# A change to a kernel

A Trainium2 kernel in Tile. Each change is traced through the code before it is run; then its result is given, and at the end why.

## The inputs

From the reference program:

~~~python
D_MODEL = 1024
BATCH = 1
SEQ = 256
DEPTH = 2
CTX_LEN = 256
GRID_W = 64
N_MIXERS = 2
ADA_CHUNKS = 6
NORM_EPS = 1e-6
HG_HEADS = 8
HG_DK = D_MODEL // HG_HEADS
HG_DV = D_MODEL // HG_HEADS
HG_CHUNK = 32
MLA_HEADS = 16
MLA_Q_LORA = 256
MLA_KV_LORA = 128
MLA_NOPE = 64
MLA_ROPE = 32
MLA_V = 64
MLA_QK = MLA_NOPE + MLA_ROPE
ROPE_THETA = 10000.0
Q_BLOCK = 128
MOE_GROUPS = 4
MOE_EXPERTS_PER_GROUP = 8
MOE_EXPERTS = MOE_GROUPS * MOE_EXPERTS_PER_GROUP
MOE_TOP_K = 2
MOE_FF = 512
MOE_BLOCK = 256
kernel_name = 'hybrid_hgrn2_mla_hmoe_dit'
_drawn_inputs = setup_inputs
def setup_inputs(seed: int = 0) -> dict:
    key = jax.random.key(seed)
    ks = jax.random.split(key, 25)
    n_hg = (DEPTH + 1) // 2
    n_mla = DEPTH // 2
    D = D_MODEL
    def nrm(k, shape, scale):
        return scale * jax.random.normal(k, shape, jnp.float32)
    return {
        'x': nrm(ks[0], (BATCH, SEQ, D), 1.0),
        'c': nrm(ks[1], (BATCH, D), 1.0),
        'ctx': nrm(ks[2], (BATCH, CTX_LEN, D), 1.0),
        'c_ctx': nrm(ks[3], (D,), 1.0),
        'ada_w': nrm(ks[4], (DEPTH, D, ADA_CHUNKS * D), 0.5 * D ** -0.5),
        'ada_b': nrm(ks[5], (DEPTH, ADA_CHUNKS * D), 0.02),
        'norm_mix_g': 1.0 + nrm(ks[6], (DEPTH, D), 0.02),
        'norm_ffn_g': 1.0 + nrm(ks[7], (DEPTH, D), 0.02),
        'hg_w_in': nrm(ks[8], (n_hg, D, 5 * D), D ** -0.5),
        'hg_lower_bounds': nrm(ks[9], (2, DEPTH + 1, D), 0.1),
        'hg_out_norm_g': 1.0 + nrm(ks[10], (n_hg, HG_DV), 0.02),
        'hg_w_out': nrm(ks[11], (n_hg, D, D), D ** -0.5),
        'mla_w_in': nrm(ks[12], (n_mla, D, MLA_Q_LORA + MLA_KV_LORA + MLA_ROPE), D ** -0.5),
        'mla_q_norm_g': 1.0 + nrm(ks[13], (n_mla, MLA_Q_LORA), 0.02),
        'mla_kv_norm_g': 1.0 + nrm(ks[14], (n_mla, MLA_KV_LORA), 0.02),
        'mla_w_qb': nrm(ks[15], (n_mla, MLA_Q_LORA, MLA_HEADS * MLA_QK), MLA_Q_LORA ** -0.5),
        'mla_w_kvb': nrm(ks[16], (n_mla, MLA_KV_LORA, MLA_HEADS * (MLA_NOPE + MLA_V)), MLA_KV_LORA ** -0.5),
        'mla_q_qknorm_g': 1.0 + nrm(ks[17], (n_mla, MLA_QK), 0.02),
        'mla_k_qknorm_g': 1.0 + nrm(ks[18], (n_mla, MLA_QK), 0.02),
        'mla_w_out': nrm(ks[19], (n_mla, MLA_HEADS * MLA_V, D), (MLA_HEADS * MLA_V) ** -0.5),
        'moe_w_group': nrm(ks[20], (DEPTH, D, MOE_GROUPS), D ** -0.5),
        'moe_w_expert': nrm(ks[21], (DEPTH, D, MOE_EXPERTS), D ** -0.5),
        'moe_w_gate': nrm(ks[22], (DEPTH, MOE_EXPERTS, D, MOE_FF), D ** -0.5),
        'moe_w_up': nrm(ks[23], (DEPTH, MOE_EXPERTS, D, MOE_FF), D ** -0.5),
        'moe_w_down': nrm(ks[24], (DEPTH, MOE_EXPERTS, MOE_FF, D), MOE_FF ** -0.5),
    }
def setup_inputs(seed=0):
    import zlib
    import numpy as np
    out = dict(_drawn_inputs(seed))
    spreads = {}
    factors = {'ctx': 2.773,
     'norm_mix_g': 6.807,
     'norm_ffn_g': 3.434,
     'hg_lower_bounds': 8.0,
     'hg_out_norm_g': 7.33,
     'mla_q_norm_g': 8.0,
     'mla_kv_norm_g': 8.0,
     'mla_q_qknorm_g': 8.0,
     'mla_k_qknorm_g': 8.0}
    for name, (base, spread) in spreads.items():
        noise = np.random.default_rng([zlib.crc32(name.encode()), seed]).standard_normal(out[name].shape)
        drawn = base * np.exp(spread * noise) if base else spread * noise
        out[name] = jnp.asarray(drawn.astype(out[name].dtype))
    for name, factor in factors.items():
        out[name] = (out[name] * factor).astype(out[name].dtype)
    return out
~~~

## The kernel

This version passes the check below. Parts that the changes do not touch are left out, as marked.

~~~python
from contextlib import ExitStack
import numpy as np
import concourse.bass as bass
import concourse.tile as tile
from concourse import mybir
from concourse.masks import make_identity
F32 = mybir.dt.float32
F32R = mybir.dt.float32r
F16 = mybir.dt.float16
BF16 = mybir.dt.bfloat16
I32 = mybir.dt.int32
U8 = mybir.dt.uint8
# ... lines 13 to 16 left out
DRAM = bass.MemoryType.DRAM
EPS = 1e-6
TABLE = "natural_log_exp_and_others"
D = 1024
T = 512
NH = 8
E = 32
CAP = 64
SM_SCALE = float(96 ** -0.5)
def prepare(inputs):
    a = {k: np.asarray(v) for k, v in inputs.items()}
    f = np.float32
    o = {}
    o["xall"] = np.concatenate([a["ctx"][0], a["x"][0]], axis=0)
    cc = np.stack([a["c"][0], a["c_ctx"]], axis=-1)
    o["cc"] = cc.reshape(8, 128, 2).transpose(1, 0, 2).reshape(128, 16)
    o["ada_w"] = a["ada_w"].reshape(2, 8, 128, 3, 2048).transpose(0, 3, 1, 2, 4).copy()
    o["ada_w"][0, 0] = a["ada_w"][0, :, 0:2048].reshape(8, 128, 2, 8, 128).transpose(3, 1, 0, 2, 4).reshape(8, 128, 2048)
    ab = np.zeros((2, 3, 4, 32, 512), f)
    ab[:, :, :, 0, :] = a["ada_b"].reshape(2, 3, 4, 512)
    ab[:, :, :, 1, :] = a["ada_b"].reshape(2, 3, 4, 512)
    o["ada_b"] = ab.reshape(2, 3, 128, 512)
    gf = np.zeros((2, 2, 32, 512), f)
    gf[:, :, 0, :] = a["norm_ffn_g"].reshape(2, 2, 512)
    gf[:, :, 1, :] = a["norm_ffn_g"].reshape(2, 2, 512)
    o["gffn"] = gf.reshape(2, 64, 512)
    cols = [a["norm_mix_g"].reshape(2, 8, 128).transpose(2, 0, 1).reshape(128, 16),
            a["hg_lower_bounds"].reshape(2, 3, 8, 128).transpose(3, 0, 1, 2).reshape(128, 48),
            a["hg_out_norm_g"].reshape(128, 1),
            a["mla_q_norm_g"].reshape(2, 128).T,
            a["mla_kv_norm_g"].reshape(128, 1),
            a["ada_b"][0, 0:2048].reshape(16, 128).T]
    o["cols"] = np.concatenate(cols, axis=1)
    w = a["hg_w_in"][0].reshape(8, 128, 5, 8, 128)
    wh = w[:, :, [1, 2, 0, 4]]
    o["hg_w"] = wh.transpose(3, 1, 2, 0, 4).reshape(8, 128, 4096)
    wv = a["hg_w_in"][0].reshape(8, 128, 5, 2, 512)[:, :, 3]
    o["hg_wv"] = wv.transpose(2, 1, 0, 3).reshape(2, 128, 4096)
    o["hg_wo"] = a["hg_w_out"][0].reshape(2, 4, 128, 1024).transpose(0, 2, 1, 3).reshape(2, 128, 4096)
    o["mla_wi"] = a["mla_w_in"][0].reshape(8, 128, 416).transpose(1, 0, 2)
    o["mla_wq"] = a["mla_w_qb"][0].reshape(2, 128, 1536).transpose(1, 0, 2)
    o["mla_wkv"] = a["mla_w_kvb"][0]
    o["mla_wo"] = a["mla_w_out"][0].reshape(2, 4, 128, 1024).transpose(0, 2, 1, 3).reshape(2, 128, 4096)
    o["qkg"] = np.concatenate([a["mla_q_qknorm_g"], a["mla_k_qknorm_g"]], axis=1)
    rows = np.repeat(np.arange(4), 64)
    colp = np.tile(np.arange(64), 4)
    inv = (f(10000.0) ** (-np.arange(0, 16, 2, dtype=f) / f(16))).astype(f)
    ang = np.stack([rows, colp], axis=-1).astype(f)[..., None] * inv
    cs = np.stack([np.cos(ang), np.sin(ang)], axis=0).astype(f).reshape(2, 2, 128, 1, 16)
    o["cs"] = np.repeat(cs, 4, axis=3).transpose(2, 0, 1, 3, 4).reshape(128, 256)
    rw = np.concatenate([a["moe_w_group"], a["moe_w_expert"]], axis=2)
# ... lines 68 to 74 stand in the diff
        self.ctx, self.tc, self.nc, self.I, self.out = ctx, tc, tc.nc, I, out
        self.dbg = dbg or {}
        self.slots = []
    def dump(self, name, ap):
        if name in self.dbg:
            self.nc.gpsimd.dma_start(self.dbg[name], ap)
    def setup(self):
        tc, nc, ctx, I = self.tc, self.nc, self.ctx, self.I
        nc.scalar.preload_act_table_set(TABLE)
        self.cp = cp = ctx.enter_context(tc.tile_pool(name="const", bufs=1))
        self.dp = ctx.enter_context(tc.tile_pool(name="dscr", bufs=1, space=DRAM))
        self.sp = ctx.enter_context(tc.tile_pool(name="small", bufs=2))
        self.ident = cp.tile([128, 128], F32, tag="ident", name="ident")
        make_identity(nc, self.ident)
        self.cols = cp.tile([128, 84], F32, tag="cols", name="cols")
        nc.scalar.dma_start(self.cols, I["cols"])
        nc.vector.tensor_scalar(self.cols[:, 76:84], self.cols[:, 76:84], 1.0, None, op0=ALU.add)
        self.cc = cp.tile([128, 16], F32, tag="cc", name="cc")
        nc.scalar.dma_start(self.cc, I["cc"])
        self.eps = cp.tile([128, 1], F32, tag="eps", name="eps")
        nc.vector.memset(self.eps, EPS)
        cS = self.cS = cp.tile([128, 8, 32], F32, tag="cS", name="cS")
        nc.vector.memset(cS, 0.0)
        sg = self.sp.tile([128, 16], F32, tag="sg16", name="sg16")
        self.sigmoid(sg, self.cc, -1)
        nc.vector.tensor_tensor(cS[:, :, 0:2], self.cc.rearrange("p (k v) -> p k v", v=2),
                                sg.rearrange("p (k v) -> p k v", v=2), op=ALU.mult)
        self.colA = [cp.tile([128, 8, 2], F32, tag=f"colA{l}", name=f"colA{l}") for l in range(2)]
        self.colB = [cp.tile([128, 8, 2], F32, tag=f"colB{l}", name=f"colB{l}") for l in range(2)]
        self.colAf = [cp.tile([128, 8, 2], F32, tag=f"colAf{l}", name=f"colAf{l}") for l in range(2)]
        self.colBf = [cp.tile([128, 8, 2], F32, tag=f"colBf{l}", name=f"colBf{l}") for l in range(2)]
        self.ada_d = [self.dp.tile([4, 2, 1024], F32, tag=f"adad{l}", name=f"adad{l}") for l in range(2)]
        self.iota = cp.tile([128, 512], F32, tag="iota", name="iota")
        with tc.tile_pool(name="iotap", bufs=1, reuse_waits="tile") as ip:
            iota_i = ip.tile([128, 512], I32, tag="iotai", name="iotai")
            nc.gpsimd.iota(iota_i, pattern=[[1, 512]], base=0, channel_multiplier=0)
            nc.vector.tensor_copy(self.iota, iota_i)
    def pst(self, tag, bufs=1):
        return self.ps.tile([128, 512], F32, tag=tag, name=tag, bufs=bufs)
    def mm(self):
        return self.pst("mm", 4)
    def sm(self):
        self.turn_sm += 1
        return self.pst(self.of_sm[self.turn_sm % len(self.of_sm)])
    def ac(self):
        self.turn_ac += 1
        return self.pst(self.of_ac[self.turn_ac % len(self.of_ac)])
    def banks(self, sm, ac):
        self.of_sm, self.of_ac, self.turn_sm, self.turn_ac = sm, ac, -1, -1
    def add_slots(self, st, name, n, side="left"):
        pool = st.enter_context(self.tc.tile_pool(name=name, bufs=1, side=side, reuse_waits="tile"))
        for _ in range(n):
            tag = f"w{len(self.slots)}"
            self.slots.append(pool.tile([128, 4096], F32, tag=tag, name=tag))
    def set_order(self, order):
        self.order, self.turn = order, 0
    def slot(self, i=None):
        if i is None:
# ... lines 133 to 135 left out
    def rstd(self, ss, n, w, tag):
        V, S = self.nc.vector, self.nc.scalar
# ... lines 138 to 140 left out
        V.tensor_scalar(m, ss, -0.5 / n, -0.5 * EPS, op0=ALU.mult, op1=ALU.add)
# ... lines 142 to 147 left out
        V.scalar_tensor_tensor(r, m, 1.5, r, op0=ALU.add, op1=ALU.mult)
# ... lines 149 to 155 left out
    def ada_first(self, j, ring):
        nc, I = self.nc, self.I
        w = ring.tile([128, 8, 256], F32, tag="aw", name="aw", bufs=4)
        nc.sync.dma_start(w.rearrange("p k n -> p (k n)"), I["ada_w"][0, 0, j])
        ps = self.ac()
# ... lines 161 to 165 left out
        pt = self.sm()
# ... lines 167 to 169 left out
        nc.vector.tensor_reduce(d, pt[:, 0:256].rearrange("p (z a r) -> p z r a", z=2, r=32)[:, :, 0:2, :], axis=AX.X, op=ALU.add)
        B, A = self.colB[0][:, j, :], self.colA[0][:, j, :]
        nc.vector.tensor_scalar(B, d[:, 0, :], self.cols[:, 68 + j:69 + j], None, op0=ALU.add)
        nc.vector.tensor_scalar(A, d[:, 1, :], self.cols[:, 76 + j:77 + j], self.cols[:, j:j + 1], op0=ALU.add, op1=ALU.mult)
    def ada_piece(self, l, g, k, ps, w, tmp):
        nc, I = self.nc, self.I
        nc.sync.dma_start(w, I["ada_w"][l, g, k])
# ... lines 177 to 184 left out
        (nc.scalar if l else nc.sync).dma_start(b, I["ada_b"][l, g])
        nc.vector.tensor_tensor(S, self.ada_ps, b, op=ALU.add)
        if g == 2:
            gf = gf[0:64]
            (nc.scalar if l else nc.sync).dma_start(gf, I["gffn"][l])
            nc.vector.scalar_tensor_tensor(S[0:64], S[0:64], 1.0, gf, op0=ALU.add, op1=ALU.mult)
        pt = self.sm()
# ... lines 192 to 196 left out
        if g == 0:
            col(self.colB[l], 0)
            gm = self.cols[:, l * 8:(l + 1) * 8].rearrange("p (a j) -> p a j", a=2)
            for v in range(2):
                nc.vector.scalar_tensor_tensor(self.colA[l][:, :, v].rearrange("p (a j) -> p a j", a=2), pv[:, 2:4, :, v],
                                               1.0, gm, op0=ALU.add, op1=ALU.mult)
# ... lines 203 to 219 left out
    def split(self, raw, pool, shape, bufs=3):
# ... lines 221 to 223 left out
        L = pool.tile(shape, F32R, tag="wL", name="wL", bufs=bufs)
        nc.vector.tensor_tensor(L, raw, H, op=ALU.subtract)
        return H, L
    def hgrn(self):
        tc, nc, I = self.tc, self.nc, self.I
        PE, V, S, G = nc.tensor, nc.vector, nc.scalar, nc.gpsimd
        with ExitStack() as left, ExitStack() as st:
# ... lines 231 to 237 left out
            def vstep(acc, k, H, L):
                c = slice(k % 2 * 512, k % 2 * 512 + 512)
                for tt in range(4):
                    ts = slice(tt * 128, tt * 128 + 128)
# ... lines 242 to 244 left out
            with tc.tile_pool(name="hin", bufs=1, side="right", reuse_waits="tile") as ip:
                ss = self.sp.tile([128, 4], F32, tag="ss", name="ss")
                xn = []
                for tt in range(4):
                    xi = ip.tile([128, 1024], F32, tag="xin", name="xin", bufs=4)
                    nc.sync.dma_start(xi, I["xall"][tt * 128:(tt + 1) * 128, :])
                    xn.append(xi)
                xT = ip.tile([128, 8, 512], F32, tag="xT", name="xT")
                for tt in range(4):
                    jk = xT[:, tt * 2:tt * 2 + 2, :].rearrange("p a b -> p (a b)")
# ... lines 255 to 257 left out
                def turn(k):
# ... lines 259 to 261 left out
                    (S.copy if k % 2 else V.tensor_copy)(xT[:, k, :], pt)
# ... lines 263 to 265 left out
                for k in range(8):
                    if k % 2 == 0:
                        c = slice(k * 512, k * 512 + 1024)
                        nc.sync.dma_start(raw[:, c], I["hg_wv"][0][:, c])
                    self.ada_first(k, ip)
                    h = ip.tile([128, 512], F32, tag="htmp", name="htmp", bufs=2)
                    for v in range(2):
                        c = slice(256 - 256 * v, 512 - 256 * v)
                        V.tensor_scalar(h[:, c], xT[:, k, c], self.colA[0][:, k, v:v + 1], self.colB[0][:, k, v:v + 1],
                                        op0=ALU.mult, op1=ALU.add)
# ... lines 276 to 280 left out
                for k in range(8):
                    if k % 2 == 0:
                        H, L = self.split(raw[:, k * 512:k * 512 + 1024], wp, [128, 1024])
                    vstep(acc, k, H, L)
            self.dump("hT", hH)
            cw = st.enter_context(tc.tile_pool(name="hgb", bufs=1, side="right", reuse_waits="tile"))
            m32 = cw.tile([128, 128], F32, tag="m32", name="m32")
            masks = []
            for d in range(2):
                sgn = 1 if d == 0 else -1
                nc.vector.memset(m32, 1.0)
                G.affine_select(out=m32, in_=m32, pattern=[[sgn, 128]], compare_op=ALU.is_ge, fill=0.0, base=0,
# ... lines 293 to 295 left out
                masks.append(m)
# ... lines 297 to 300 left out
            for b in scT:
                G.memset(b, 0.0)
# ... lines 303 to 314 left out
            V.tensor_tensor(om, e3[:, :, 1, :], e3[:, :, 2, :], op=ALU.add)
            V.tensor_tensor(mx, om, e3[:, :, 0, :], op=ALU.add)
# ... lines 317 to 325 left out
            def ada_some(n):
                for _ in range(n):
                    self.ada_piece(*ada_todo.pop(0), self.mm, aring.tile([128, 2048], F32, tag="aw", name="aw", bufs=2),
                                   lambda: [hp.tile([128, 512], F32, tag="adx", name=f"ad{t}", bufs=4) for t in "bsg"])
            def vproj(i, V4):
                acc_ = acc
                if i:
                    acc_, raw = [self.mm() for _ in range(4)], self.slot()
                    nc.sync.dma_start(raw, I["hg_wv"][i])
                    for q in range(4):
                        H, L = self.split(raw[:, q * 1024:(q + 1) * 1024], wp, [128, 1024])
# ... lines 337 to 341 left out
            def dir_pre(h, d, z):
# ... lines 343 to 345 left out
                G.memset(g[:, :, 0:1], 0.0)
# ... lines 347 to 349 left out
                V.tensor_tensor_scan(gf, smask.rearrange("p t j -> p (t j)"), gf, 0.0, op0=ALU.mult, op1=ALU.add)
# ... lines 351 to 376 left out
            def core(h, V4, hh, dd, sq, gs, dst):
                vs = slice(hh * 128, hh * 128 + 128)
                Sst, qts, scs = [], [], []
                both = cw.tile([128, 512], F32, tag="on", name="both")
                for d in range(2):
# ... lines 382 to 388 left out
                    qts.append(qt)
# ... lines 390 to 402 left out
                    scs.append(sc)
                    if d:
                        V.tensor_tensor(both, scs[0], sc, op=ALU.add)
                    order = [0, 1, 2, 3] if d == 0 else [1, 0, 3, 2]
                    pk = self.sm()
# ... lines 408 to 412 left out
                    pd = self.sm()
                    for i in range(3):
                        cs = slice(i * 128, i * 128 + 128)
# ... lines 416 to 418 left out
                    for i in range(1, 3):
                        V.scalar_tensor_tensor(ss[:, i, :], ss[:, i - 1, :], x["E"][:, order[i], 6:7], pd[:, i * 128:(i + 1) * 128],
                                               op0=ALU.mult, op1=ALU.add)
                    Sst.append((ss, {order[i + 1]: i for i in range(3)}))
                po = self.ac()
                for tt in range(4):
                    ts = slice(tt * 128, tt * 128 + 128)
                    ops = [(both[:, ts], V4[:, tt, vs])]
                    for d in range(2):
                        ss, pos = Sst[d]
                        if tt in pos:
                            ops.append((qts[d][:, ts], ss[:, pos[tt], :]))
                    for i, (l_, r_) in enumerate(ops):
                        PE.matmul(po[:, ts], l_, r_, start=(i == 0), stop=(i == len(ops) - 1))
                ssq = cw.tile([128, 4], F32, tag="ssq", name="ssq", bufs=2)
                on = cw.tile([128, 4, 128], F32, tag="on", name="on", bufs=1)
                for tt in range(4):
                    ts = slice(tt * 128, tt * 128 + 128)
# ... lines 437 to 440 left out
                pt = self.sm()
# ... lines 442 to 444 left out
            for h in range(8):
# ... lines 446 to 450 left out
                nc.sync.dma_start(raw, I["hg_w"][h])
                for q in range(4):
                    H, L = self.split(raw[:, q * 1024:(q + 1) * 1024], wp, [128, 1024])
                    p = self.mm()
                    for k in range(8):
                        c = slice(k * 128, k * 128 + 128)
# ... lines 457 to 459 left out
                    if q < 2:
                        dd.append(dir_pre(h, q, p))
# ... lines 462 to 472 left out
                def dst():
                    if h < 7:
                        return oT[:, h, :]
                    o7.append(cw.tile([128, 512], F32, tag="on", name="o7"))
# ... lines 477 to 483 left out
            for i in range(2):
                nc.sync.dma_start(wop[i], I["hg_wo"][i])
# ... lines 486 to 489 left out
            for h in range(8):
                o = oT[:, h, :] if h < 7 else o7[0]
                S.copy(oH[:, h, :], o)
                (V if h % 2 else G).tensor_tensor(oL[:, h, :], o, oH[:, h, :], op=ALU.subtract)
            for tt in range(4):
                S.dma_start(x[:, tt, :], I["xall"][tt * 128:(tt + 1) * 128, :])
            acc = [[self.mm(), self.mm()], [self.mm(), self.mm()]]
            parts = {}
            def out_proj(tts, hs, ns=(0, 1)):
                for h in hs:
                    if h not in parts:
                        parts[h] = self.split(wop[h // 4][:, (h % 4) * 1024:(h % 4) * 1024 + 1024], wp, [128, 1024])
                    H, L = parts[h]
                    for tt in tts:
                        ts = slice(tt * 128, tt * 128 + 128)
                        for n in ns:
                            c = slice(n * 512, n * 512 + 512)
# ... lines 507 to 516 left out
            acc += [[self.sm(), self.ac()], scP]
# ... lines 518 to 520 left out
            del parts[4]
# ... lines 522 to 538 left out
    def load_router(self, pool, l):
        self.rw = pool.tile([128, 8, 36], F32, tag="rw", name="rw")
        (self.nc.gpsimd if l else self.nc.sync).dma_start(self.rw, self.I["rw"][l])
    def router(self, pool, l, pb):
        PE, V, rw = self.nc.tensor, self.nc.vector, self.rw
# ... lines 544 to 548 left out
        for v in ([0] if l else [1, 0]):
            o = slice(64 + v * 64, 64 + v * 64 + 36)
# ... lines 551 to 555 left out
    def residual(self, tt, acc, row, n=None):
        nc, x = self.nc, self.x
        for n in range(2) if n is None else (n,):
            ns = slice(n * 512, n * 512 + 512)
            t = self.tmp()
            nc.vector.tensor_tensor(t, acc[n], row[n], op=ALU.mult)
            nc.vector.tensor_tensor(x[:, tt, ns], x[:, tt, ns], t, op=ALU.add)
    def tmp(self):
        return self.mp.tile([128, 512], F32, tag="tmp", name="tmp", bufs=2 if self.l else 3)
    def open_moe(self, l, NT):
        tc, nc = self.tc, self.nc
        PE, V = nc.tensor, nc.vector
# ... lines 568 to 571 left out
        self.mp = mp = st.enter_context(tc.tile_pool(name=f"moe{l}", bufs=1, side="right", reuse_waits="tile"))
# ... lines 573 to 601 left out
    def route_constants(self):
        G = self.nc.gpsimd
        G.tensor_scalar(self.rio, self.iota[:, 0:E], -1.0, float(E), op0=ALU.mult, op1=ALU.add)
        G.memset(self.far, -1e30)
        tri32 = self.tmp()[:, 0:128]
        G.memset(tri32, 1.0)
        G.affine_select(out=tri32, in_=tri32, pattern=[[1, 128]], compare_op=ALU.is_gt, fill=0.0, base=0, channel_multiplier=-1)
        G.tensor_copy(self.tri, tri32)
        G.memset(self.ones, 1.0)
    def turned(self, tt, b, S):
# ... lines 612 to 615 left out
        xT = self.xrT(tt, b)
        (S.copy if S is self.nc.scalar else S.tensor_copy)(xT.rearrange("p k t -> p (k t)"), pt)
        return xT
# ... lines 619 to 622 left out
    def turned_logits(self, lg, xT, b, v):
        for k in range(4):
            self.nc.tensor.matmul(lg[:, 0:36], xT[:, k, :], self.rwA[v][:, b * 4 + k, :], start=(b == 0 and k == 0),
                                  stop=(b == 1 and k == 3))
    def route_tile(self, tt, v):
        V, S = self.nc.vector, self.nc.scalar
# ... lines 629 to 634 left out
        V.scalar_tensor_tensor(self.lo[:, i, :], lg[:, 0:36], r, self.rb[v], op0=ALU.mult, op1=ALU.add)
# ... lines 636 to 640 left out
    def choice(self, tt):
        nc, rp, rio, Cb, V = self.nc, self.rp, self.rio, self.Cb, self.nc.vector
# ... lines 643 to 663 left out
        V.tensor_tensor(el.rearrange("p (g e) -> p g e", g=4), lo[:, 4:36].rearrange("p (g e) -> p g e", g=4),
                        other.rearrange("p (g o) -> p g o", o=1).to_broadcast([128, 4, 8]), op=ALU.add)
        yield
        for c in range(2):
# ... lines 668 to 671 left out
            if c == 0:
                V.scalar_tensor_tensor(el, a, -2e30, el, op0=ALU.mult, op1=ALU.add)
                yield
        V.tensor_tensor(Cb[:, i, :], self.A[0][:, i, :], self.A[1][:, i, :], op=ALU.add)
        yield
    def route_rank(self, tt):
        nc, Cb = self.nc, self.Cb
        PE, V = nc.tensor, nc.vector
# ... lines 680 to 684 left out
        V.scalar_tensor_tensor(self.Rm[:, i, :], pr[:, 0:E], 1.0, Cb[:, i, :], op0=ALU.add, op1=ALU.mult)
    def route_last(self, tt, acc, row):
        nc, x, rp = self.nc, self.x, self.rp
        PE, V, S, G = nc.tensor, nc.vector, nc.scalar, nc.gpsimd
        i = tt if self.NT == 4 else tt - 2
        ET = mybir.EngineType
        with self.tc.manual_schedule(engines={ET.DVE, ET.Activation}):
# ... lines 692 to 696 left out
            xT = [self.turned(tt, 0, V), None]
            S.activation(self.h2L[:, i, :], xt, AF.Square, accum_out=ss)
            xT[1] = self.turned(tt, 1, S)
# ... lines 700 to 703 left out
            for b in range(2):
                self.turned_logits(lg, xT[b], b, 0)
# ... lines 706 to 709 left out
            V.scalar_tensor_tensor(self.lo[:, i, :], lg[:, 0:36], r, self.rb[0], op0=ALU.mult, op1=ALU.add)
# ... lines 711 to 713 left out
    def route_pair(self, a, b, acc, finish):
        nc, x = self.nc, self.x
        V, S = nc.vector, nc.scalar
        ET = mybir.EngineType
        with self.tc.manual_schedule(engines={ET.PE, ET.DVE, ET.Activation}):
            ss = self.rp.tile([128, 2, 2], F32, tag="rs2", name="rs2")
            lg = {}
            def half(tt, n):
                ns = slice(n * 512, n * 512 + 512)
                V.tensor_tensor(x[:, tt, ns], x[:, tt, ns], acc[tt][n], op=ALU.add)
                S.activation(self.h2L[:, tt - a, ns], x[:, tt, ns], AF.Square, accum_out=ss[:, n, tt - a:tt - a + 1])
            finish(a, 0)
            finish(a, 1)
            half(a, 0)
            finish(b, 0)
            half(a, 1)
            x0 = self.turned(a, 0, S)
            finish(b, 1)
# ... lines 732 to 738 left out
            V.tensor_tensor(ss[:, 0, :], ss[:, 0, :], ss[:, 1, :], op=ALU.add)
# ... lines 740 to 745 left out
            for tt in (a, b):
                V.scalar_tensor_tensor(self.lo[:, tt - a, :], lg[tt][:, 0:36], r[tt], self.rb[0], op0=ALU.mult, op1=ALU.add)
# ... lines 748 to 754 left out
    def h2_parts(self, tt, n, v, r, pre=None):
        V, S, G = self.nc.vector, self.nc.scalar, self.nc.gpsimd
        i = tt if self.NT == 4 else tt - 2
        some = lambda t: t.rearrange("p (q m k) -> p m q k", m=2, k=4)[:, n]
# ... lines 759 to 762 left out
        else:
            if not pre:
                V.tensor_tensor(y, xt, some(self.rA[v]), op=ALU.mult)
            V.scalar_tensor_tensor(y, y, r, some(self.rB[v]), op0=ALU.mult, op1=ALU.add)
        yq = y.rearrange("p q k -> p k q")
        H, L = [h[:, i, n * 512:n * 512 + 512].rearrange("p (k q) -> p k q", k=4) for h in (self.h2H, self.h2L)]
        S.copy(H, yq)
        G.tensor_tensor(L, yq, H, op=ALU.subtract)
# ... lines 771 to 773 left out
    def select(self, rm, tt, by=1):
        iota1 = self.iota[:, 1:65].rearrange("p (a b j) -> p a b j", a=1, b=1)
        self.nc.vector.tensor_tensor(self.sel[:, tt:tt + by], iota1.to_broadcast([128, by, 4, 64]),
                                     rm[:, tt:tt + by].rearrange("p t (e o) -> p t e o", o=1).to_broadcast([128, by, 4, 64]),
                                     op=ALU.is_equal)
    def take(self, pt, b, tt):
        r, last = self.sel[:, tt].rearrange("p e j -> p (e j)"), tt == self.NT - 1
        for k in range(2):
            c = slice((b * 2 + k) * 128, (b * 2 + k + 1) * 128)
            o = pt[:, k * 256:(k + 1) * 256]
            self.nc.tensor.matmul(o, self.h2H[:, tt, c], r, start=(tt == 0 and k == 0), stop=False)
            self.nc.tensor.matmul(o, self.h2L[:, tt, c], r, start=False, stop=(last and k == 1))
    def take_early(self, tt):
        if tt == 0:
            self.early = 0
            self.banks(["p4", "p5"], ["p6", "p7"])
            self.pts = [self.sm(), self.sm(), self.ac(), self.ac()]
# ... lines 791 to 794 left out
    def moe(self):
        tc, nc, I, l, NT, mp = self.tc, self.nc, self.I, self.l, self.NT, self.mp
        PE, V, S, G = nc.tensor, nc.vector, nc.scalar, nc.gpsimd
        NTOK = NT * 128
        x = self.x if NT == 4 else self.x[:, 2:4, :]
        with self.moe_st, ExitStack() as st:
# ... lines 801 to 804 left out
            idxf = mp.tile([128, 16], F32, tag="idxf", name="idxf")
            wsl = mp.tile([128, 16], F32, tag="wsl", name="wsl")
# ... lines 807 to 817 left out
            def weights():
# ... lines 819 to 822 left out
                G.iota(toki, pattern=[[128, NT]], base=1, channel_multiplier=1)
# ... lines 824 to 827 left out
                V.tensor_scalar(den, e2, 1.0, None, op0=ALU.add)
# ... lines 829 to 831 left out
                for k in range(2):
                    z0, z1 = TW[k][:, :, 0, :], TW[k][:, :, 1, :]
                    V.tensor_tensor(z0, A[k], Rm, op=ALU.mult)
                    V.tensor_reduce(col(rank[k]), z0, axis=AX.X, op=ALU.add)
# ... lines 836 to 844 left out
            def tables():
                pt = self.ac()
                n = 0
                for k in range(2):
                    B = hid()[:, 0:NT * 128].rearrange("p (t a j) -> p t a j", t=NT, a=2)
                    V.tensor_tensor(B, iota1.to_broadcast([128, NT, 2, 64]),
                                    rank[k].rearrange("p (t a b) -> p t a b", a=1, b=1).to_broadcast([128, NT, 2, 64]), op=ALU.is_equal)
                    for tt in range(NT):
                        PE.matmul(pt[:, 0:64], B[:, tt].rearrange("p r j -> p (r j)"), TW[k][:, tt].rearrange("p a e -> p (a e)"),
                                  start=(n == 0), stop=(n == 2 * NT - 1))
                        n += 1
                for a in range(2):
                    hs = slice(a * 64, a * 64 + 64)
                    src = pt[hs, 0:64].rearrange("p (z i b) -> p z i b", z=2, b=2)
                    V.tensor_scalar(idxf[hs], src[:, 0, :, a], -1.0, None, op0=ALU.add)
                    V.tensor_copy(wsl[hs], src[:, 1, :, a])
            b2 = st.enter_context(tc.tile_pool(name=f"moec{l}", bufs=1, side="right", reuse_waits="tile"))
            if l:
                hid = lambda: self.x[:, 1, 0:512]
                hidT = lambda: self.x[:, 1, 512:1024].rearrange("p (j t) -> p j t", j=4)
            else:
                hid = self.tmp
                hidT = lambda: b2.tile([128, 4, 128], F32, tag="hT", name="hT", bufs=1)
            iota1 = self.iota[:, 1:65].rearrange("p (a b j) -> p a b j", a=1, b=1)
            def give(xT, pt, b):
                pv = pt.rearrange("p (k a j) -> p k a j", k=2, a=2)
                if l:
                    for k in range(2):
                        kk = b * 2 + k
                        cA, cB = [t[:, kk:kk + 1] for t in self.cAB]
                        S.activation(xT[0][:, kk, :], pv[:, k, 0, :], AF.Identity, scale=cA, bias=cB)
                        V.tensor_scalar(xT[1][:, kk, :], pv[:, k, 1, :], cA, cB, op0=ALU.mult, op1=ALU.add)
                else:
                    S.copy(xT[0][:, b * 2:b * 2 + 2, :], pv[:, :, 0, :])
                    V.tensor_copy(xT[1][:, b * 2:b * 2 + 2, :], pv[:, :, 1, :])
            def dispatch(rm, then=None):
                xT = [b2.tile([128, 8, 128], F32, tag="xT", name="xT", bufs=3) for _ in range(2)]
                if then:
                    for tt in range(self.early, NT - 1):
                        self.take_early(tt)
                    self.select(rm, NT - 1)
                    for b in range(4):
                        self.take(self.pts[b], b, NT - 1)
                        give(xT, self.pts[b], b)
                        if b:
                            then(xT, b * 2)
                else:
                    self.select(rm, 0, NT)
                    for b in range(4):
                        pt = self.sm()
                        for tt in range(NT):
# ... lines 896 to 912 stand in the diff
                    PE.matmul(p[a * 64:(a + 1) * 64, :], xT[:, k, a * 64:(a + 1) * 64], ws[a][:, k * 512:(k + 1) * 512],
                              start=(k == 0), stop=(k == 7))
            def write_out(ns):
                nc.sync.dma_start(self.out[0].rearrange("(t p) c -> p t c", t=2)[:, :, ns], x[:, :, ns])
            def write_out_part(n, w_):
# ... lines 918 to 929 stand in the diff
                Gm = b2.tile([128, NTOK], F32R, tag="G", name="G", bufs=1)
                V.tensor_scalar(Gm, self.iota[:, 0:NTOK], fc, None, op0=ALU.is_equal)
# ... lines 932 to 948 stand in the diff
                PE.matmul(pc, g, yH, start=True, stop=False)
# ... lines 950 to 975 stand in the diff
                    ws = wload(src, i)
                    p = self.mm()
                    for k in range(8):
                        product(p, xT, ws, k)
                    pgu.append(p)
                ws = wload(I["wd"], i)
                hi = hid()
# ... lines 983 to 989 stand in the diff
                    yH, yL = parts()
                    weighed(ps[n], wc, yH, yL)
                    yield
                    for tt in range(NT):
                        give_back(tt, n, 512, Gm, yH, yL, self.mm if tt == 2 else None)
            def fetch(q):
                xT = [b2.tile([128, 8, 128], F32, tag="xT", name="xT", bufs=3) for _ in range(2)]
                todo = list(range(4))
                self.select(Rm[:, :, q * 4:q * 4 + 4], 0, NT)
                def step():
                    b = todo.pop(0)
                    pt = self.sm()
                    for tt in range(NT):
                        self.take(pt, b, tt)
# ... lines 1004 to 1010 stand in the diff
                        xq = nxt
                    xT = xq[a]
                    one, last = 2 if i == 1 else i == 2, i == 15
                    if i:
                        ws = wload(I["wg"], i, 4 if one else 2 if last else 1, one=one == 2 and l == 0)
                        p = self.mm()
                        for k in range(8):
                            product(p, xT, ws, k)
                    else:
# ... lines 1020 to 1026 stand in the diff
                        fstep()
                        fstep()
                    ws = wload(I["wu"], i, 4 if one else 2 if last else 1, one=one == 2 and l == 1)
                    p = self.mm()
# ... lines 1031 to 1047 stand in the diff
                    cfx = mp.tile([128, 4], F32, tag="cfx", name="cfx")
                    rmx = mp.tile([128, NT, 4], F32, tag="rmx", name="rmx")
                    with tc.For_i(CAP, mxv, CAP) as b0:
                        for k in range(2):
                            V.tensor_scalar(rank[k], rank[k], -float(CAP), None, op0=ALU.add)
                        V.tensor_scalar(Rm, Rm, -float(CAP), None, op0=ALU.add)
                        tables()
                        with tc.For_i(0, 8, 1) as q:
                            qv = nc.values_load(quad_i[0:1, bass.ds(q, 1)], min_val=0, max_val=NTOK)
                            with tc.If(qv > b0):
                                V.tensor_copy(rmx, Rm[:, :, bass.ds(q * 4, 4)])
                                V.tensor_copy(cfx[:, 0:2], idxf[:, bass.ds(q * 2, 2)])
                                V.tensor_copy(cfx[:, 2:4], wsl[:, bass.ds(q * 2, 2)])
                                xT = dispatch(rmx)
                                for a in range(2):
                                    pair(q * 2 + a, xT[a], cfx[:, a:a + 1], cfx[:, 2 + a:3 + a])
                    if l:
                        write_out(slice(0, D))
            p, ws = self.mm(), wload(I["wg"], 0)
            xT = dispatch(Rm[:, :, 0:4], lambda t, k: [product(p, t[0], ws, j) for j in range(k - 2, k)])
            for k in (6, 7):
                product(p, xT[0], ws, k)
            weights()
            tables()
            ET = mybir.EngineType
            with tc.manual_schedule(engines={ET.PE, ET.DVE, ET.Activation}):
                stream(p, xT)
            if l == 0:
                self.mla_load()
                self.set_order([0, 1, 3])
            overflow()
            self.dump(f"xm{l}", x)
    def mla_load(self):
        nc, I = self.nc, self.I
        self.wi, self.wq, self.wkv = [self.slot(i) for i in (5, 2, 6)]
        nc.sync.dma_start(self.wi[:, 0:3328], I["mla_wi"].rearrange("p k n -> p (k n)"))
        PE, V = nc.tensor, nc.vector
        wi = self.wi[:, 0:3328].rearrange("p (k n) -> p k n", k=8)
        cB = self.wq[:, 3840:4096].rearrange("p (k r) -> p k r", k=8)
        V.memset(cB, 0.0)
        V.tensor_copy(cB[:, :, 0:2], self.colB[1])
        pb = self.mm()
        for k in range(8):
            a = k % 4
            PE.matmul(pb[a * 32:(a + 1) * 32, 0:416], cB[:, k, :], wi[:, k, :], start=(k < 4), stop=(k >= 4))
        nc.scalar.copy(self.wi[:, 3328:3744], pb[:, 0:416])
    def mla_bias(self, pool):
        nc = self.nc
        t = self.wi[:, 3328:3744]
        sel = pool.tile([128, 2], F32, tag="bsel", name="bsel")
        bw = {}
        for v, c0, o in ((1, 256, 3744), (0, 0, 3328)):
            nc.vector.tensor_reduce(sel[:, v:v + 1], self.ident[:, v:128:32], axis=AX.X, op=ALU.add)
# ... lines 1101 to 1105 left out
    def mla(self):
        tc, nc, I = self.tc, self.nc, self.I
        PE, V, S, G = nc.tensor, nc.vector, nc.scalar, nc.gpsimd
        x = self.x
        with ExitStack() as left, ExitStack() as right:
            self.banks(["p4", "p5"], ["p6"])
            al = left.enter_context(tc.tile_pool(name="al", bufs=1, reuse_waits="tile"))
            ar = right.enter_context(tc.tile_pool(name="ar", bufs=1, side="right", reuse_waits="tile"))
# ... lines 1114 to 1117 left out
            hT = s0[:, 0:2048].rearrange("p (b k t) -> p b k t", b=2, k=8)
            gq, gk = [wkv[:, c:c + 96].rearrange("p (o c) -> p o c", o=1) for c in (2048, 2144)]
            cs = wkv[:, 2240:2496].rearrange("p (z h a j) -> p z h a j", z=2, h=8, a=2)
            nc.sync.dma_start(wkv[:, 0:2048], I["mla_wkv"])
            nc.sync.dma_start(wkv[:, 2048:2240], I["qkg"].to_broadcast([128, 192]))
            nc.sync.dma_start(wkv[:, 2240:2496], I["cs"])
            wo = [self.slot(i) for i in (3, 4)]
            for t in (wq, *wo):
                G.tensor_copy(t[:, 0:1], x[:, 3, 1023:1024])
            nc.sync.dma_start(wq[:, 0:3072], I["mla_wq"].rearrange("p k n -> p (k n)"))
# ... lines 1128 to 1137 left out
            for tt in range(4):
                v = 0 if tt >= 2 else 1
                ts = slice(tt * 128, tt * 128 + 128)
                y = x[:, tt, :]
                for b in range(2):
                    pt = self.sm()
                    for k in range(4):
                        PE.transpose(pt[:, k * 128:(k + 1) * 128], y[:, (b * 4 + k) * 128:(b * 4 + k + 1) * 128], self.ident)
                    for k in range(4):
                        kk = b * 4 + k
                        self.scale(k, hT[:, tt % 2, kk, :], pt[:, k * 128:(k + 1) * 128], self.colA[1][:, kk, v:v + 1])
# ... lines 1149 to 1157 left out
                for k in range(8):
                    PE.matmul(p[:, c0:416], hT[:, tt % 2, k, :], wi[:, k, c0:416], start=(k == 0), stop=(k == 7))
                c = ar.tile([128, 512], F32, tag="pr", name="c", bufs=3)
                V.scalar_tensor_tensor(c[:, c0:416], p[:, c0:416], rx, bw[v], op0=ALU.mult, op1=ALU.add)
# ... lines 1162 to 1181 left out
            def rope(src, cs_, nh):
                v = src.rearrange("p h (a z j) -> p h a z j", a=2, z=2)
# ... lines 1184 to 1192 left out
                V.tensor_tensor(x2, x2, t1, op=ALU.add)
            for t in range(2):
                rope(kg[:, t + 2:t + 3, :], cs[:, :, 4 * t:4 * t + 1], 1)
            def prep(g):
# ... lines 1197 to 1208 left out
                V.tensor_reduce(sq, q2, axis=AX.X, op=ALU.add)
# ... lines 1210 to 1213 left out
                for t in range(2):
                    pt = self.sm()
# ... lines 1216 to 1230 left out
                V.tensor_reduce(sk.rearrange("p t (h o) -> p (t h) o", o=1), sqt, axis=AX.X, op=ALU.add)
                V.tensor_tensor(sk, sk, skr.rearrange("p (t o) -> p t o", o=1).to_broadcast([128, 4, 4]), op=ALU.add)
# ... lines 1233 to 1239 left out
                for j in range(4):
                    pt = self.sm()
# ... lines 1242 to 1245 left out
            def attend(g, qT, kT, vS):
                for j in range(2):
                    po = self.ac()
                    PTs = []
                    for hh in range(2):
                        h = 2 * j + hh
                        PT = ar.tile([128, 4, 256], F32, tag="PT", name="PT", bufs=4)
                        PTs.append(PT)
                        for t in range(2):
# ... lines 1255 to 1259 left out
                            sm = ar.tile([128, 1], F32, tag="smx", name="smx", bufs=8)
                            S.activation(pr, p, AF.Exp, bias=nm, accum_out=sm)
                            V.reciprocal(sm, sm)
                            V.tensor_scalar(pr, pr, sm, None, op0=ALU.mult)
                            pt = self.sm()
# ... lines 1265 to 1275 left out
            for i in range(5, 16):
                aw.append([s0[:, 2048:4096], *half(s5)][i % 3])
# ... lines 1278 to 1283 left out
            for g in range(4):
# ... lines 1285 to 1288 left out
                if g < 3:
                    ready.append(prep(g + 1))
                else:
                    for i in range(2):
                        nc.sync.dma_start(wo[i], I["mla_wo"][i])
                    gm = self.row(1, 0, 0, x[:, 1, :])
                    for j in range(8):
                        G.tensor_tensor(wo_(j), wo_(j), gm, op=ALU.mult)
                    H0, H1 = [ar.tile([128, 1024], F32R, tag=t, name="partH") for t in ("sqt", "q")]
                    L = ar.tile([128, 2048], F32R, tag="kk", name="partL")
                    parts = {0: (H0, L[:, 0:1024]), 1: (H1, L[:, 1024:2048])}
                    for j in range(2):
                        S.copy(parts[j][0], wo_(j))
                        G.tensor_tensor(parts[j][1], wo_(j), parts[j][0], op=ALU.subtract)
                attend(g, *ready[g])
            acc = [[self.mm(), self.mm()], [self.mm(), self.mm()]]
            def out_proj(tts, js, ns=(0, 1)):
                for j in js:
                    if j not in parts:
                        parts[j] = self.split(wo_(j), wp, [128, 1024], 3)
                    H, L = parts[j]
                    for t in tts:
                        ts = slice(t * 128, t * 128 + 128)
                        for n in ns:
                            c = slice(n * 512, n * 512 + 512)
# ... lines 1314 to 1327 left out
        self.ps = self.ctx.enter_context(self.tc.tile_pool(name="ps", bufs=1, space=PSUM, reuse_waits="tile"))
# ... lines 1329 to 1337 left out
def kernel(**inputs):
# ... lines 1339 to 1343 left out
    feeds, I = {}, {}
    for name, a in arrays.items():
        feeds[f"in_{name}_dram"] = a
        I[name] = nc.dram_tensor(f"in_{name}_dram", a.shape, mybir.dt.from_np(a.dtype), kind="ExternalInput").ap()
    out = nc.dram_tensor("out_0_dram", (1, 256, 1024), F32, kind="ExternalOutput").ap()
    with _tile.TileContext(nc) as tc, ExitStack() as ctx:
        K(ctx, tc, I, out).run()
    r = _run(nc, [feeds], core_ids=[0])
    return r.results[0]["out_0_dram"]
~~~

## The check

Each version is built for the chip and then run in the instruction-level simulator with its race detector on. The run must end, and the outputs must be finite and agree with the reference within bounds. A version can fail by a data race, a semaphore race, a deadlock, NaN or inf, wrong values, a read of memory that it has not written, or a refusal by the build. The simulator fills memory that was never written with NaN and refuses most reads of bytes that still belong to an earlier tile. Tile gives a tile its slot at its first write; tiles of one tag take their slots in the order in which the code first writes them, while other ready work may be reordered; a deadlock over slots is found when the kernel is built.

## Change 1, to the kernel above

~~~diff
--- before.py
+++ after.py
@@ -68,7 +68,8 @@
     o["rw"] = rw.reshape(2, 8, 128, 36).transpose(0, 2, 1, 3)
     o["wg"] = a["moe_w_gate"].reshape(2, 32, 128, 4096)
     o["wu"] = a["moe_w_up"].reshape(2, 32, 128, 4096)
-    o["wd"] = a["moe_w_down"].reshape(2, 32, 128, 4096)
+    wd = a["moe_w_down"].reshape(2, 32, 128, 4, 4, 256)
+    o["wd"] = wd.transpose(0, 1, 2, 4, 3, 5).reshape(2, 32, 128, 4096)
     return {k: np.ascontiguousarray(v) for k, v in o.items()}
 class K:
     def __init__(self, ctx, tc, I, out, dbg=None):
@@ -896,17 +897,14 @@
                             self.take(pt, b, tt)
                         give(xT, pt, b)
                 return xT
-            def wload(src, i, parts=1, by=1, one=False):
+            def wload(src, i, parts=1, one=False):
                 ws = [self.slot() for _ in range(2)]
                 turns = [(c, a) for c in range(parts) for a in range(2)]
                 for c, a in sorted(turns, key=lambda t: t[1]) if one else turns:
                     e = 2 * i + a
                     s_ = src[l, e] if isinstance(i, int) else src[l, bass.ds(e, 1)].rearrange("o p f -> (o p) f")
-                    if parts == 1:
-                        nc.sync.dma_start(ws[a], s_)
-                    else:
-                        w_, s_ = [t.rearrange("p (j n c) -> p j n c", j=by, n=parts)[:, :, c, :] for t in (ws[a], s_)]
-                        nc.sync.dma_start(w_, s_)
+                    f = slice(c * 4096 // parts, (c + 1) * 4096 // parts)
+                    nc.sync.dma_start(ws[a][:, f], s_[:, f])
                 return ws
             def product(p, xT, ws, k):
                 for a in range(2):
@@ -918,12 +916,12 @@
                 write_out(slice(n * w_, n * w_ + w_))
             def hidden(hi, p_up):
                 V.tensor_tensor(hi, hi, p_up, op=ALU.mult)
-            def turn_hidden(hi):
+            def turn_hidden(hi, hT=None):
                 pt = self.sm()
                 hv = hi.rearrange("p (q j) -> p j q", j=4)
                 for j in range(4):
                     PE.transpose(pt[:, j * 128:(j + 1) * 128], hv[:, j, :], self.ident)
-                hT = hidT()
+                hT = hidT() if hT is None else hT
                 S.copy(hT, pt.rearrange("p (j t) -> p j t", j=4))
                 return hT
             def onehot(fc):
@@ -932,17 +930,19 @@
                 return Gm
             def down(hT, ws, n, w_):
                 p = self.mm()[:, 0:w_]
+                m = w_ // 256
                 for j in range(4):
                     for a in range(2):
-                        PE.matmul(p[a * 64:(a + 1) * 64, :], hT[:, j, a * 64:(a + 1) * 64],
-                                  ws[a][:, j * 1024 + n * w_:j * 1024 + n * w_ + w_], start=(j == 0), stop=(j == 3))
+                        w = ws[a].rearrange("p (n j c) -> p j n c", n=4, j=4)[:, j, n * m:(n + 1) * m, :]
+                        PE.matmul(p[a * 64:(a + 1) * 64, :].rearrange("p (n c) -> p n c", n=m), hT[:, j, a * 64:(a + 1) * 64], w,
+                                  start=(j == 0), stop=(j == 3))
                 return p
             def weighed(p, wc, yH, yL):
                 S.activation(yH, p, AF.Copy, scale=wc)
                 V.scalar_tensor_tensor(yL, p, wc, yH, op0=ALU.mult, op1=ALU.subtract)
             def parts():
                 return [b2.tile([128, 512], F32R, tag=t, name=t, bufs=1) for t in ("yH", "yL")]
-            def give_back(tt, n, w_, Gm, yH, yL, bank=None, adder=V):
+            def give_back(tt, n, w_, Gm, yH, yL, bank=None):
                 ns = slice(n * w_, n * w_ + w_)
                 pc = (bank or self.ac)()[:, 0:w_]
                 g = Gm[:, tt * 128:(tt + 1) * 128]
@@ -950,26 +950,27 @@
                 PE.matmul(pc, g, yL, start=False, stop=True)
                 t = self.tmp()[:, 0:w_]
                 V.tensor_tensor(t, pc, rG[vec(tt)][:, ns], op=ALU.mult)
-                adder.tensor_tensor(x[:, tt, ns], x[:, tt, ns], t, op=ALU.add)
-            def finish(hT, Gm, ws, wc, last):
-                w_ = 256 if last else 512
-                def scatter(n, yH, yL):
+                V.tensor_tensor(x[:, tt, ns], x[:, tt, ns], t, op=ALU.add)
+            def finish(*todo, last=False):
+                yHL, wait = [], []
+                def scatter(n, w_, Gm, yH, yL, out):
                     for tt in range(NT):
-                        odd = last and tt % 2
-                        give_back(tt, n, w_, Gm, yH, yL, self.sm if odd else None, G if odd and n < 3 else V)
-                    if last and l:
+                        give_back(tt, n, w_, Gm, yH, yL, self.sm if w_ < 512 and tt % 2 else None)
+                    if out:
                         write_out_part(n, w_)
-                yHL, todo = [], []
-                for n in range(1024 // w_):
-                    p = down(hT, ws, n, w_)
-                    if n * w_ % 512 == 0:
-                        yHL = parts()
-                    yH, yL = [t[:, n * w_ % 512:n * w_ % 512 + w_] for t in yHL]
-                    weighed(p, wc, yH, yL)
-                    if todo:
-                        scatter(*todo.pop())
-                    todo.append((n, yH, yL))
-                scatter(*todo.pop())
+                for z, (hT, i, fc, ws, w_) in enumerate(todo):
+                    for n in range(1024 // w_):
+                        p = down(hT, ws, n, w_)
+                        if n * w_ % 512 == 0:
+                            yHL = parts()
+                        yH, yL = [t[:, n * w_ % 512:n * w_ % 512 + w_] for t in yHL]
+                        weighed(p, i, yH, yL)
+                        if wait:
+                            scatter(*wait.pop())
+                        if n == 0:
+                            Gm = onehot(fc)
+                        wait.append((n, w_, Gm, yH, yL, last and l and z == len(todo) - 1))
+                scatter(*wait.pop())
             def pair(i, xT, fc, wc):
                 pgu = []
                 for src in (I["wg"], I["wu"]):
@@ -983,7 +984,7 @@
                 S.activation(hi, pgu[0], AF.Silu)
                 hidden(hi, pgu[1])
                 hT = turn_hidden(hi)
-                finish(hT, onehot(fc), ws, wc, False)
+                finish((hT, wc, fc, ws, 512))
             def back(i, ps, Gm):
                 wc = wsl[:, i:i + 1]
                 for n in range(2):
@@ -1004,7 +1005,7 @@
                     give(xT, pt, b)
                 return xT, step
             def stream(p0, xT0):
-                bk, xq, nxt, fstep = iter(()), xT0, None, None
+                bk, xq, nxt, fstep, ends = iter(()), xT0, None, None, []
                 for i in range(16):
                     a, q = i % 2, i // 2
                     if i and a == 0:
@@ -1020,7 +1021,8 @@
                         p = p0
                     hi = hid()
                     S.activation(hi, p, AF.Silu)
-                    next(bk, None)
+                    if not last:
+                        next(bk, None)
                     if a == 0 and q < 7:
                         nxt, fstep = fetch(q + 1)
                     elif q < 7:
@@ -1031,17 +1033,23 @@
                     for k in range(8):
                         product(p, xT, ws, k)
                     hidden(hi, p)
-                    next(bk, None)
-                    hT = turn_hidden(hi)
+                    if not last:
+                        next(bk, None)
+                    hT = turn_hidden(hi, b2.tile([128, 4, 128], F32, tag="xT", name="hT2", bufs=3) if last else None)
                     if q < 7:
                         fstep()
-                    Gm = onehot(idxf[:, i:i + 1])
-                    ws = wload(I["wd"], i, 4 if last or one else 1, 4 if last else 1)
-                    if last:
-                        finish(hT, Gm, ws, wsl[:, i:i + 1], True)
-                    else:
+                    if i < 14:
+                        Gm = onehot(idxf[:, i:i + 1])
+                        ws = wload(I["wd"], i, 4 if one else 1)
                         bk = back(i, [down(hT, ws, n, 512) for n in range(2)], Gm)
                         next(bk)
+                    else:
+                        ends.append((hT, i))
+                todo = []
+                for hT, i in ends:
+                    w_ = 512 if l == 0 and i == 14 else 256
+                    todo.append((hT, wsl[:, i:i + 1], idxf[:, i:i + 1], wload(I["wd"], i, 1024 // w_), w_))
+                finish(*todo, last=True)
             def overflow():
                 mxv = nc.values_load(nblk_i[0:1, 0:1], min_val=0, max_val=NTOK)
                 with tc.If(mxv > CAP):
~~~

### Trace

1. Hunks in order.
 - `prepare`: `wd` goes from per-partition order (j, 1024) to (n=4, j=4, c=256).
 - `wload`: drops `by`; each part is a contiguous run of 4096/parts columns.
 - `turn_hidden`: takes an optional destination tile.
 - `down`: reads the weights through the (n j c) view; output viewed as [64, m, 256].
 - `give_back`: loses `adder`.
 - `finish`: takes several experts with their own widths, and calls `onehot` inside. Touches tags yH, yL, G, the mm banks, ac/sm banks and tmp.
 - `pair`: calls the new `finish`.
 - `stream`: experts 14 and 15 are both put off to one `finish`; expert 15's hidden goes into tag xT; `next(bk)` is skipped when `last`.

2. Does the new layout match `down`? Host offset within a partition is n*1024 + j*256 + c. The view `"p (n j c) -> p j n c"` with n=4, j=4 has c=256. For w_=512, m=2: n=0 takes blocks 0..1 (output columns 0..511), n=1 takes 2..3 (512..1023). For w_=256, m=1: block n. Output `p[a*64:(a+1)*64].rearrange("p (n c) -> p n c", n=m)` is [64, m, 256], the same order as the operand, and at most 512 fp32, which is one bank. The partition step remains in dim 0, so the operands are legal. `pair` and `back` both read `wd` through `down`, so no reader uses the old order.

3. Do parts cover the tile? parts=4: 0:1024, 1024:2048, 2048:3072, 3072:4096, and part c is exactly block n=c for all j. parts=2: 0:2048 and 2048:4096, matching w_=512. parts=1: everything. For `wg`/`wu` with parts 4 the slices are contiguous columns, as `by=1` gave before. The dynamic source is rearranged to 2-D before `s_[:, f]`. This closes.

4. Is the generator of expert 13 drained before its calls stop? `bk = back(13)`, then `next(bk)` performs the weighing of n=0. Trip i=14 has two `next(bk, None)`: the first gives back n=0 and weighs n=1, the second gives back n=1 and ends. At i=15 nothing remains, so `if not last` loses no work.

5. Can hT of expert 14 be overwritten by expert 15? For l=1 it lives in `self.x[:, 1, 512:1024]`, while expert 15's `hi` is `self.x[:, 1, 0:512]`, disjoint. Expert 15's hT goes to a tag "xT" tile. Tiles of that tag are numbered 0,1 for q=0 up to 14,15 for q=7; number 16 is `hT2`. With bufs=3 it needs number 13 or earlier finished, and tile 13 was last read at i=13. The `hT` tag (l=0, bufs=1) gets no second tile before `finish`. No conflict here.

6. Weight slots: the list loop loads `wd` of 14 and of 15, four slots, before any `down`. The ring order set for the stream is left out; `mla_load` uses indices 5, 2 and 6, so at least seven slots exist there. Whether the order has four or more entries is not printed, and this rests open.

7. Now `finish` in layer 0, where `w_ = 512 if l == 0 and i == 14`, NT=4. The first entry is (hT14, w_=512), the second (hT15, w_=256). Code order by engine, first trips:
 - z=0, n=0: `down` on PE; `parts()` gives yH#1, yL#1; `weighed` writes yH#1 on ACT and yL#1 on DVE; `wait` is empty; Gm on DVE; append.
 - z=0, n=1: `down` on PE; `n * w_ % 512 == 0` again (512 % 512), so `parts()` gives yH#2, yL#2; `weighed` writes them; only afterwards `scatter(*wait.pop())` runs `give_back` for tt=0..3, reading yH#1 and yL#1.

8. Question: `parts()` has `bufs=1`, so what lets yL#2 be written? The slot must first be released by yL#1, whose release depends on all its accessors, including the four `PE.matmul(pc, g, yL, ...)` of tt=0..3, later in the code. `V.scalar_tensor_tensor(yL, ...)` of n=1 therefore waits for all four give-back matmul pairs. The call is inside `with tc.manual_schedule(engines={ET.PE, ET.DVE, ET.Activation})`, which by its name and use holds those engines to code order. On DVE the give-back reads `V.tensor_tensor(t, pc, ...)` stand after that write.

9. Can PE issue all four pairs without those DVE reads? The bank argument is `self.sm if w_ < 512 and tt % 2 else None`. With w_=512 it is None for each tt, so every pc comes from `self.ac()`. The printed setting is `self.banks(["p4", "p5"], ["p6", "p7"])`, and `pst` has bufs=1. Taking p6 first (p7 first changes nothing): tt=0 takes p6, tt=1 takes p7, tt=2 wants p6 again. That needs the tt=0 read of pc on DVE. It stands behind the yL#2 write, which waits for tt=2 and tt=3 on PE. The ring is closed: DVE yL#2 → PE tt=2 → DVE read tt=0 → DVE yL#2.

10. Could the same ring have existed before the change? The old last expert used w_=256, so a second `parts()` came at n=2, ahead of the scatter of n=1, the same early write. But odd tt used `self.sm`, giving p6, p4, p7, p5: four separate banks whose earlier readers belonged to the scatter of n=0 and stood ahead in DVE order. PE could finish all four pairs alone, yL#1 was released, and DVE went on. The old 512-wide use was only in `pair`, reached from `overflow()` outside the `manual_schedule` block, where DVE work may be reordered. So the difference is exactly the new 512-wide entry under fixed order.

11. Could more ac banks save it? `mm` holds 4 banks and the names p4..p7 the other 4 of PSUM's 8, as the Trainium skill's PSUM page counts them. Even three ac banks would make tt=3 wait for tt=0's reader; only all four names in `of_ac` would avoid it. Left-out lines in `moe` might call `banks` again, but the printed setting has two, and `back` sending `tt == 2` to `self.mm` agrees with two.

12. Remaining places. At z=1, n=0 in layer 0, `parts()` precedes the scatter of z=0's n=1, again 512 wide with four ac pairs: the same ring a second time. In layer 1 both entries are 256 wide and NT=2, so tt=0 uses ac and tt=1 uses sm; no ring arises. Gm (bufs=1) of z=1 is built after the last scatter of z=0, so its release comes first in order. `write_out_part` fires only for l=1 and the last entry, when all earlier additions into x are ordered by data.

13. Weighing: layout, weight parts, generator and hT storage hold. The slot ring for four `wd` tiles is unprinted. The fault met first is the circular wait on yL's single slot and the ac banks in layer 0's `finish`, present on any schedule that keeps the code's order on PE and DVE, and of the kind found as a slot deadlock at build. Forecast: deadlock; the remaining doubt is an unseen `banks` setting.

Verdict before the run: it deadlocks (chance of passing: 12 in 100).

### Result

The version deadlocked.

~~~text
DeadlockException: Deadlock detected!
Tile yH_6538 (needed by I-6540, InstActivation from kernel.py::941) is waiting for a slot of tag 'yH' (without tag= or offset=, a tile's tag is its name) of pool 'moec0' (bufs=1); all of that tag's slots are held by yH_6523.
Tile p7_6554 (needed by I-6555, InstMatmult from kernel.py::949) is waiting for a slot of tag 'p7' (without tag= or offset=, a tile's tag is its name) of pool 'ps' (bufs=1); all of that tag's slots are held by p7_6542.
If the tiles on a line above must be live at the same time, raise bufs= for their tag or give some of them another tag.
  line 1357, in kernel: with _tile.TileContext(nc) as tc, ExitStack() as ctx:
~~~

## Trying a fix

Steps 7 to 9 found it: line 941 needs the slot of yH_6523, whose tt=2 reader at line 949 needs p7, held by p7_6542 of tt=0. The `w_ < 512` test must go, so odd tt takes `self.sm` at either width.

~~~diff
--- before.py
+++ after.py
@@ -956,5 +956,5 @@
                 def scatter(n, w_, Gm, yH, yL, out):
                     for tt in range(NT):
-                        give_back(tt, n, w_, Gm, yH, yL, self.sm if w_ < 512 and tt % 2 else None)
+                        give_back(tt, n, w_, Gm, yH, yL, self.sm if tt % 2 else None)
                     if out:
                         write_out_part(n, w_)
~~~

Four give-backs alternate over two ac and two sm banks, so PE finishes them with only readers that stand earlier on DVE and ACT. Both 512-wide scatters of layer 0, and `pair`, are covered by the one line, with no added space. The main doubt is the unprinted slot order: four `wd` tiles must be live together, and with fewer than four entries the values would be wrong. Chance of passing: 85 in 100.

The patched version passed the check.

The run confirms that the one line opens the ring: the build orders both layers and the outputs agree, though the patched version was not run on a chip. It cures the fault and keeps the change's 512-wide entry and late loads of `wd`. Its values also remove the doubt about four live `wd` tiles. `pair` takes the two more banks too, though its old form passed without them.

## Why change 1 failed

The rule that decides is that a slot goes to its next tile only when the last use of the tile in it is done; it comes from the message and the code. With the order of DVE and PE fixed, no bank that one of the four give-backs takes may still wait, when it is taken, for an earlier give-back's reader that stands behind the next weighing.

Before the change these lines had the early `parts()` as well, at n=2 with `w_ = 256`. The `self.sm` for odd `tt` protected them.

On a chip. The build stops while the instructions are being ordered, so no program exists and nothing reaches a chip.

The trace in hindsight. Step 9 decided it, with step 8 supplying the slot wait. Steps 8 and 13 follow `yL`; the message names the `yH` tile of the same `parts()` call. The DVE write of `yL` reads that `yH`, so it waits in the same ring. Step 9 took p6 first and said that p7 first changes nothing, and p7 first is what the message shows.

Step 8 judged `manual_schedule` by its name and use, and step 11 could not rule out an unseen `banks` call; the message bears out the fixed order and the two ac banks. Step 10's "only in `pair`" holds for `finish`: `back` was also 512 wide under the fixed order, but it writes the next `yH` and `yL` only after its four give-backs. Step 6's doubt about weight slots is settled by the patched version, which passes with the same loads. The second ring of step 12, at z=1, is absent there, since odd `tt` use `sm`.

To carry over. When the consumers of a `bufs=1` tile stand in the code behind the write of the next tile of its tag, under a fixed engine order, count the PSUM banks that all of them take: if a bank comes round again and its earlier reader stands behind that write on the same engine, the order closes into a ring.
